# A change to a kernel

A Trainium2 kernel in Tile for eight cores. Each change is traced through the code before it is run; then its result is given, and at the end why.

## The inputs

From the reference program:

~~~python
D_MODEL = 1024
BATCH = 1
SEQ = 1024
DEPTH = 1
HEAD_DIM = 64
N_HEADS_A = 8
N_KV_A = 2
GQA_GROUP = N_HEADS_A // N_KV_A
N_HEADS_B = 8
WIDTH_A = N_HEADS_A * HEAD_DIM
WIDTH_B = N_HEADS_B * HEAD_DIM
KV_WIDTH_A = N_KV_A * HEAD_DIM
IN_WIDTH = WIDTH_A + 2 * KV_WIDTH_A + 3 * WIDTH_B
D_FF = 2816
CONV_WIDTH = 3
GRID_W = 64
ROPE_THETA = 10000.0
ROPE_AXIS_DIM = HEAD_DIM // 2
Q_BLOCK = 128
DIL_BLOCK = 64
DILATED_PATTERNS = ((128, 1), (512, 4), (2048, 16))
NORM_EPS = 1e-6
NEG_INF = -1e30
kernel_name = "hybrid_gqa_axialrope_dilated_alibi_convffn"
_drawn_inputs = setup_float32
def setup_float32(seed: int = 0) -> dict:
    key = jax.random.key(0)
    ks = jax.random.split(key, 16)
    f32 = jnp.float32
    def gain(k, n):
        return 1.0 + 0.05 * jax.random.normal(k, (n,), f32)
    return {
        "x": jax.random.normal(ks[0], (BATCH, SEQ, D_MODEL), f32),
        "norm1_g": gain(ks[1], D_MODEL),
        "w_in": jax.random.normal(ks[2], (D_MODEL, IN_WIDTH), f32) * D_MODEL ** -0.5,
        "qa_norm_g": gain(ks[3], HEAD_DIM),
        "ka_norm_g": gain(ks[4], HEAD_DIM),
        "qb_norm_g": gain(ks[5], HEAD_DIM),
        "kb_norm_g": gain(ks[6], HEAD_DIM),
        "outa_norm_g": gain(ks[7], WIDTH_A),
        "outb_norm_g": gain(ks[8], WIDTH_B),
        "w_out": jax.random.normal(ks[9], (WIDTH_A + WIDTH_B, D_MODEL), f32) * (WIDTH_A + WIDTH_B) ** -0.5,
        "norm2_g": gain(ks[10], D_MODEL),
        "w_up": jax.random.normal(ks[11], (D_MODEL, 2 * D_FF), f32) * D_MODEL ** -0.5,
        "conv_w": jax.random.normal(ks[12], (CONV_WIDTH, 2 * D_FF), f32) * CONV_WIDTH ** -0.5,
        "conv_b": 0.02 * jax.random.normal(ks[13], (2 * D_FF,), f32),
        "w_down": jax.random.normal(ks[14], (D_FF, D_MODEL), f32) * D_FF ** -0.5,
    }
def setup_float32(seed=0):
    import zlib
    import numpy as np
    out = dict(_drawn_inputs(seed))
    spreads = {}
    factors = {'conv_b': 4.717}
    for name, (base, spread) in spreads.items():
        noise = np.random.default_rng([zlib.crc32(name.encode()), seed]).standard_normal(out[name].shape)
        drawn = base * np.exp(spread * noise) if base else spread * noise
        out[name] = __import__('jax').numpy.asarray(drawn.astype(out[name].dtype))
    for name, factor in factors.items():
        out[name] = (out[name] * factor).astype(out[name].dtype)
    return out
def setup_inputs():
    return {k: jnp.asarray(v).astype(jnp.bfloat16) for k, v in setup_float32(0).items()}
~~~

## The kernel

This version passes the check below. Parts that the changes do not touch are left out, as marked.

~~~python
import contextlib
import numpy as np
import concourse.bass as bass
from concourse import mybir
BF = mybir.dt.bfloat16
F32 = mybir.dt.float32
I32 = mybir.dt.int32
A = mybir.AluOpType
AF = mybir.ActivationFunctionType
AX = mybir.AxisListType
ET = mybir.EngineType
EPS = 1e-6
NEG = -1e30
LIMIT = 0x41A00000
GRP = [list(range(8))]
def input_shard_spec():
    return {}
def _bf16(a):
    return np.ascontiguousarray(a.astype(mybir.dt.np(BF)))
def _tables():
    rows = 1024 // 64
    row = np.repeat(np.arange(rows, dtype=np.float32), 64)
    col = np.tile(np.arange(64, dtype=np.float32), rows)
    inv = (np.float32(10000.0) ** (-np.arange(0, 32, 2, dtype=np.float32) / 32)).astype(np.float32)
    ar, ac = row[:, None] * inv[None], col[:, None] * inv[None]
    cr, sr, cc, sc = np.cos(ar), np.sin(ar), np.cos(ac), np.sin(ac)
    C = np.concatenate([cr, cr, cc, cc], 1)
    S = np.concatenate([-sr, sr, -sc, sc], 1)
    cs = np.stack([C, S], 1).reshape(8, 128, 2, 64).transpose(1, 2, 0, 3)
    p = np.arange(128)[:, None]
    b = np.zeros((8, 128, 640), np.float64)
    for h in range(8):
        slope = 2.0 ** (-(h + 1))
        d = np.arange(256)[None] - 64 - p
        b[h, :, :256] = np.where(np.abs(d) <= 64, -slope * np.abs(d), NEG)
        for i in range(3):
            d = np.arange(128)[None] + 128 * (1 - i) - p
            m = (np.abs(d) <= 64).astype(np.float64) + (d % 4 == 0)
            b[h, :, 256 + 128 * i : 384 + 128 * i] = np.where(
                m > 0, -slope * 4 * np.abs(d) + np.log(np.maximum(m, 1)), NEG
            )
    return _bf16(cs), _bf16(b), _bf16(np.exp(b)), _bf16(np.eye(128))
def kernel(tc, ins, outs):
    nc = tc.nc
    V, S, G, T = nc.vector, nc.scalar, nc.gpsimd, nc.tensor
# ... lines 46 to 50 left out
    es = contextlib.ExitStack()
    def sbp(st, name, side="left", bufs=1):
        return st.enter_context(tc.sbuf_pool(name=name, bufs=bufs, side=side, reuse_waits="tile"))
    def psp(st, name, side="left", bufs=1):
        return st.enter_context(tc.psum_pool(name=name, bufs=bufs, side=side, reuse_waits="tile"))
    with es:
        cst = sbp(es, "cst")
        wts = sbp(es, "wts")
        ident = cst.tile([128, 128], BF, name="ident")
        vecT = cst.tile([128, 4, 44], F32, name="vecT")
        taps = cst.tile([128, 11, 4, 3], BF, name="taps")
        gT = cst.tile([128, 3, 8], F32, name="gT")
        blk = cst.tile([128, 128], BF, name="blk")
        onesD = cst.tile([128, 128], BF, name="onesD")
        epsc = cst.tile([128, 1], F32, name="epsc")
        send = [cst.tile([128, 8, 66 + 2 * h], BF, name=f"send{h}") for h in range(2)]
        recv = [cst.tile([128, 8, 66 + 2 * h], BF, name=f"recv{h}") for h in range(2)]
        xown = [cst.tile([128, 8, 66 + 2 * h], BF, name=f"xown{h}") for h in range(2)]
        wout = wts.tile([128, 8, 1024], BF, name="wout")
        wup = [wts.tile([128, 8, 2, 256], BF, name=f"wup{i}") for i in range(11)]
        ea = contextlib.ExitStack()
        att = sbp(ea, "att", "right")
        pap = sbp(ea, "pap", "right", 3)
        eb = contextlib.ExitStack()
        p1 = sbp(eb, "p1")
        wk = sbp(eb, "wk", bufs=2)
        vec = p1.tile([44, 4, 128], BF, name="vec")
        vg = p1.tile([8, 3, 128], BF, name="vg")
        gq = p1.tile([128, 4, 64], BF, name="gq")
        x_sb = p1.tile([128, 8, 1024], BF, name="x_sb")
        w_sb = p1.tile([128, 8, 6, 64], BF, name="w_sb")
        tab = p1.tile([128, 2, 8, 64], BF, name="tab")
        xT = p1.tile([128, 8, 1028], BF, name="xT")
        ropeC = p1.tile([128, 8, 2, 64], BF, name="ropeC")
        ropeS = p1.tile([128, 8, 2, 64], BF, name="ropeS")
        gsw = p1.tile([128, 2, 64], BF, name="gsw")
        ebt = att.tile([128, 640], BF, name="ebt")
        bias = att.tile([128, 640], BF, name="bias")
        def loadx(t0, n=1):
            nc.sync.dma_start(
                out=x_sb[:, t0 : t0 + n, :],
                in_=ins["x"][0, 128 * t0 : 128 * (t0 + n), :].rearrange("(t p) d -> p t d", p=128),
            )
        loadx(0)
        S.dma_start(out=ident[:], in_=d_id[:])
        S.dma_start(out=vg[0:8, 0, :], in_=ins["norm1_g"].rearrange("(j p) -> j p", p=128))
# ... lines 97 to 118 left out
        G.dma_start(out=vg[0:8, 1, :], in_=ins["norm2_g"].rearrange("(j p) -> j p", p=128))
        G.dma_start(out=vg[0:8, 2, 0:64], in_=ins["outa_norm_g"].rearrange("(j p) -> j p", p=64))
        G.dma_start(out=vg[0:8, 2, 64:128], in_=ins["outb_norm_g"].rearrange("(j p) -> j p", p=64))
        G.dma_start(out=vec[0:44, 0:3, :], in_=ins["conv_w"].rearrange("w (j p) -> j w p", p=128))
        G.dma_start(out=vec[0:44, 3, :], in_=ins["conv_b"].rearrange("(j p) -> j p", p=128))
# ... lines 124 to 140 left out
        with ea:
            cc = ec.enter_context(tc.collective(replica_groups=GRP, shared_outs=[recv[0][:], recv[1][:]], sems=2))
            qTA = att.tile([65, 1024], BF, name="qTA")
            kTA = att.tile([65, 1024], BF, name="kTA")
            qTB = att.tile([65, 1024], BF, name="qTB")
            kTB = att.tile([65, 1024], BF, name="kTB")
            vv = att.tile([128, 8, 4, 64], BF, name="vv")
            vB4 = att.tile([128, 8, 128], BF, name="vB4")
            msx = p1.tile([128, 8], F32, name="msx")
            cab = att.tile([128, 2], F32, name="cab")
            cmx = att.tile([128, 1], F32, name="cmx")
            gab = p1.tile([128, 4, 64], F32, name="gab")
            gmx = p1.tile([128, 4], F32, name="gmx")
            gB = p1.tile([128, 64], BF, name="gB")
            gBT = att.tile([128, 1], F32, name="gBT")
# ... lines 156 to 161 left out
            with contextlib.ExitStack() as ep:
# ... lines 163 to 165 left out
                def small(src, rows, n):
                    ps = pt_.tile([128, 8, 128], BF, name="psT", tag="psT")
                    for s in range(n):
                        T.transpose(ps[:, s, 0:rows], src[0:rows, s, :], ident[0:rows, 0:rows])
                    return ps[:, 0:n, 0:rows]
# ... lines 171 to 181 left out
                ps = pt_.tile([128, 8, 128], BF, name="psT", tag="psT")
# ... lines 183 to 192 left out
                for tp in range(4):
# ... lines 194 to 208 left out
                    psP = pj.tile([128, 2, 512], F32, name="psP")
                    for u in range(2):
                        t = t0 + u
                        psT = pt_.tile([128, 8, 128], BF, name="psT", tag="psT")
# ... lines 213 to 219 left out
                        scr = wk.tile([128, 1024], BF, name="scr")
# ... lines 221 to 229 left out
                    mm = wk.tile([128, 2, 5], F32, name="mm")
                    e2 = wk.tile([128, 2], F32, name="e2")
                    m4 = wk.tile([128, 2, 4], F32, name="m4")
                    sq = wk.tile([128, 2, 256], BF, name="sq")
# ... lines 234 to 241 left out
                    r5 = wk.tile([128, 2, 5], F32, name="r5")
                    S.activation(r5[:], mm[:], AF.Exp, scale=-0.5)
                    qn = wk.tile([128, 2, 2, 2, 64], BF, name="qn")
# ... lines 245 to 250 left out
                    V.tensor_tensor(
                        vv[:, t0 : t0 + 2, 0:4:3, :],
                        psP[:, :, 256:384].rearrange("p u (h d) -> p u h d", d=64),
                        r5[:, :, 4:5].unsqueeze(3).to_broadcast([128, 2, 2, 64]),
                        A.mult,
                    )
                    t1 = wk.tile([128, 4, 64], BF, name="t1")
                    t2 = wk.tile([128, 4, 64], BF, name="t2")
                    qa = qn[:, :, :, 0, :].rearrange("p u n d -> p (u n) d")
                    G.tensor_tensor(t1[:], qa, ropeC[:, t0 : t0 + 2].rearrange("p u n d -> p (u n) d"), A.mult)
                    hv = lambda ap: ap.rearrange("p u (b h i) -> p u b h i", b=2, h=2)
                    for h in range(2):
                        V.tensor_tensor(
# ... lines 264 to 267 left out
                        )
                    V.tensor_tensor(qa, t1[:], t2[:], A.add)
                    psq = pq.tile([128, 2, 2, 128], BF, name="psq")
                    for u in range(2):
                        for n in range(2):
                            T.transpose(psq[:, n, u, :], qn[:, u, n].rearrange("p a d -> p (a d)"), ident[:])
                    cs = slice(256 * tp, 256 * tp + 256)
                    S.copy(qTA[0:64, cs], psq[0:64, 0].rearrange("p t c -> p (t c)"))
                    S.copy(qTB[0:64, cs], psq[64:128, 0].rearrange("p t c -> p (t c)"))
                    V.tensor_copy(kTA[0:64, cs], psq[0:64, 1].rearrange("p t c -> p (t c)"))
                    V.tensor_scalar(
                        kTB[0:64, cs], psq[64:128, 1].rearrange("p t c -> p (t c)"), gBT[64:128, 0:1], None, A.mult
                    )
                V.tensor_copy(gT[:, 1:3, :], small(vg[:, 1:3, :], 8, 2))
                V.tensor_copy(vecT[:], small(vec[:], 44, 4))
                for w in range(3):
                    V.tensor_copy(
                        taps[:, :, :, w].rearrange("p i (g j) -> p g i j", g=2),
                        vecT[:, w, :].rearrange("p (g i j) -> p g i j", g=2, j=2),
                    )
                for h in range(2):
                    V.tensor_copy(xown[h][:], xT[:, :, bass.ds(pidv * 64 + 512 * h, 66 + 2 * h)])
            eb.close()
            dr = ea.enter_context(tc.tile_pool(name="dr", bufs=1, space=bass.MemoryType.DRAM))
            dvb = dr.tile([1024, 64], BF, name="dvb")
# ... lines 293 to 302 left out
            wdn = ffl.tile([128, 22, 1024], BF, name="wdn")
            wd = ins["w_down"].rearrange("(j p) n -> p j n", p=128)
            for j in range(22):
                for c in range(2):
                    nc.sync.dma_start(out=wdn[:, j, 512 * c : 512 * c + 512], in_=wd[:, j, 512 * c : 512 * c + 512])
            ptl = psp(es, "ptl", bufs=2)
            NT = [64, 65]
            NW = [66, 67]
            x1 = [ffl.tile([128, 8, 66 + 2 * h], BF, name=f"x1{h}") for h in range(2)]
            hT = [ffl.tile([128, 8, 66 + 2 * h], BF, name=f"hT{h}") for h in range(2)]
            sq1 = ffl.tile([128, 8, 68], BF, name="sq1")
            xg = ffl.tile([128, 8, 68], BF, name="xg")
            mixn = ffl.tile([128, 8, 68], BF, name="mixn")
            rr = [ffl.tile([128, 68], BF, name=f"rr{i}") for i in range(2)]
            rf = [ffl.tile([128, 68], F32, name=f"rf{i}") for i in range(4)]
            def rstd(h, ps, out):
                W = NW[h]
                if h == 0:
                    S.activation(rf[0][:, 0:W], ps[:, 0:W], AF.Ln, bias=epsc[:])
                    S.activation(out[:, 0:W], rf[0][:, 0:W], AF.Exp, scale=-0.5)
                    return
                a, b, y, c = [t[:, 0:W] for t in rf]
                V.tensor_scalar(a, ps[:, 0:W], EPS, None, A.add)
                V.tensor_scalar(b.bitcast(I32), a.bitcast(I32), 1, None, A.logical_shift_right)
                V.tensor_scalar(y.bitcast(I32), b.bitcast(I32), -1.0, float(0x5F3759DF), A.mult, A.add)
                for it in range(3):
                    V.tensor_tensor(b, y, y, A.mult)
                    V.scalar_tensor_tensor(c, b, -0.5, a, A.mult, A.mult)
                    V.scalar_tensor_tensor(y if it < 2 else out[:, 0:W], c, 1.5, y, A.add, A.mult)
            def gain(k):
                return lambda n: gT[:, k, :].unsqueeze(2).to_broadcast([128, 8, n])
            def bank():
                return ptl.tile([128, 512], F32, name="pt", tag="pt")
            def tail(h):
                W = NW[h]
                rv = recv[h][:, :, 0:W]
                V.tensor_tensor(sq1[:, :, 0:W], rv, rv, A.mult)
                (G if h else V).tensor_tensor(xg[:, :, 0:W], rv, gain(2)(W), A.mult)
                ps = bank()
                for k in range(8):
                    T.matmul(ps[:, 0:W], blk[:], sq1[:, k, 0:W], start=(k == 0), stop=(k == 7))
                rstd(h, ps, rr[0])
                V.tensor_tensor(mixn[:, :, 0:W], xg[:, :, 0:W], rr[0][:, 0:W].unsqueeze(1).to_broadcast([128, 8, W]), A.mult)
                for m0 in range(0, 8, 4):
                    px = bank()
                    pv = px[:, 0 : 4 * W].rearrange("p (m w) -> p m w", m=4)
                    for i in range(4):
                        m = m0 + i
                        for k in range(8):
                            T.matmul(pv[:, i, :], wout[:, k, 128 * m : 128 * m + 128], mixn[:, k, 0:W], start=(k == 0), stop=(k == 7))
                    V.tensor_tensor(x1[h][:, m0 : m0 + 4, 0:W], pv, xown[h][:, m0 : m0 + 4, 0:W], A.add)
                    xv = x1[h][:, m0 : m0 + 4, 0:W]
                    V.tensor_tensor(sq1[:, m0 : m0 + 4, 0:W], xv, xv, A.mult)
                ps = bank()
                for k in range(8):
                    T.matmul(ps[:, 0:W], onesD[:], sq1[:, k, 0:W], start=(k == 0), stop=(k == 7))
                V.tensor_tensor(xg[:, :, 0:W], x1[h][:, :, 0:W], gain(1)(W), A.mult)
                rstd(h, ps, rr[1])
                V.tensor_tensor(hT[h][:, :, 0:W], xg[:, :, 0:W], rr[1][:, 0:W].unsqueeze(1).to_broadcast([128, 8, W]), A.mult)
            kr = kTB[:].rearrange("d (m r) -> d r m", r=4)
            qr = qTB[:].rearrange("d (m r) -> d r m", r=4)
            WIN = [
                [(1, 0, 0), (2, 0, 256), (0, 1, 0), (3, 1, 192), (4, 1, 384)],
                [(5, 0, 0), (6, 0, 256), (7, 1, 0), (4, 1, 192), (3, 1, 384)],
            ]
            def span(h, t):
                lo, hi = max(128 * t - 64, 512 * h, 0), min(128 * t + 192, 512 * h + 512)
                return lo, hi, lo - 128 * t + 64
            mx = att.tile([128, 24], F32, name="mx")
            mxb = att.tile([128, 24], BF, name="mxb")
            rb = att.tile([1, 1024], F32, name="rb")
            rc = att.tile([128, 2, 512], F32, name="rc")
            po = psp(ea, "po", "right", 1)
            pS = psp(ea, "pS", "right", 2)
            def attention(h, slow, hooks={}):
                q0 = 512 * h
                oA = po.tile([128, 512], F32, name="oA", tag="oA") if not slow else oAB[0]
                oB = po.tile([128, 512], F32, name="oB", tag="oB") if not slow else oAB[1]
                started = [False]
                nB = [0]
                def pvb(out, lhsT, rhs):
                    nB[0] += 1
                    T.matmul(out, lhsT, rhs, start=not started[0], stop=(nB[0] == 13), skip_group_check=True)
                    started[0] = True
                def a_scores(tp):
                    ps = pS.tile([128, 2, 512], F32, name="ps", tag="ps")
                    for u in range(2):
                        t = 2 * tp + u
                        T.matmul(ps[:, u, :], kTA[:, 128 * t : 128 * t + 128], qTA[:, q0 : q0 + 512], start=True, stop=True)
                    PA = pap.tile([128, 2, 512], BF, name="P", tag="P")
                    S.activation(PA[:], ps[:], AF.Exp)
                    return PA
                def a_values(tp, PA):
                    for u in range(2):
                        t = 2 * tp + u
                        T.matmul(
                            oA[:],
                            vv[:, t, 0:2, :].rearrange("p a d -> p (a d)"),
                            PA[:, u, :],
                            start=(t == 0),
                            stop=(t == 7),
                        )
                def b1_scores(_):
                    ps = pS.tile([128, 2, 512], F32, name="ps", tag="ps")
# ... lines 407 to 412 left out
                    P = pap.tile([128, 2, 512], BF, name="P", tag="P")
# ... lines 414 to 426 left out
                    return P
                def b1_values(_, P):
                    for t, bk, off in WIN[h]:
                        lo, hi, _e = span(h, t)
                        pvb(oB[:, lo - q0 : hi - q0], vv[:, t, 2:4, :].rearrange("p a d -> p (a d)"), P[:, bk, off : off + hi - lo])
                def b2_scores(_):
                    ps = pS.tile([128, 2, 512], F32, name="ps", tag="ps")
                    e0 = 256 + 128 * (1 - h)
                    for r in range(4):
                        for a in range(2):
                            o = ps[:, r // 2, 256 * (r % 2) + 128 * a : 256 * (r % 2) + 128 * a + 128]
                            T.matmul(
                                o, kr[:, r, 128 * a : 128 * a + 128], qr[:, r, 128 * h : 128 * h + 128], start=True, stop=not slow
                            )
                            if slow:
                                T.matmul(o, ident[:], bias[:, e0 + 128 * a : e0 + 128 * a + 128], start=False, stop=True)
                    P = pap.tile([128, 2, 512], BF, name="P", tag="P")
                    S.activation(P[:], ps[:], AF.Exp)
                    if not slow:
                        f = lambda ap: ap.rearrange("p b (r c) -> p (b r) c", r=2)
                        V.tensor_tensor(f(P[:]), f(P[:]), ebt[:, e0 : e0 + 256].unsqueeze(1).to_broadcast([128, 4, 256]), A.mult)
                    return P
                def b2_values(_, P):
                    ov = oB[:].rearrange("p (m r) -> p r m", r=4)
                    for r in range(4):
                        for a in range(2):
                            c = 256 * (r % 2) + 128 * a
                            pvb(ov[:, r, :], vB4[:, 2 * r + a, :], P[:, r // 2, c : c + 128])
                steps = [
                    (a_scores, a_values, 0),
                    (a_scores, a_values, 1),
# ... lines 458 to 460 left out
                    (a_scores, a_values, 3),
                ]
                held = []
                for n, (sc, va, i) in enumerate(steps):
                    held.append((va, i, sc(i)))
                    if n in hooks:
                        hooks[n]()
                    if len(held) > 2:
                        f, i2, P = held.pop(0)
                        f(i2, P)
                for f, i2, P in held:
                    f(i2, P)
                return oA, oB
            def maxima():
                nc.sync.dma_start(out=bias[:], in_=d_bias[bass.ds(pid, 1), :, :].rearrange("o p f -> (o p) f"))
                for t in range(8):
                    ps = pS.tile([128, 2, 512], F32, name="ps", tag="ps")
                    for u in range(2):
                        T.matmul(
                            ps[:, u, :], qTA[0:64, 128 * t : 128 * t + 128], kTA[0:64, 512 * u : 512 * u + 512], start=True, stop=True
                        )
                    V.reduce_max(mx[:, t : t + 1], ps[:].rearrange("p a b -> p (a b)"), AX.X)
                    pb = pS.tile([128, 2, 512], F32, name="ps", tag="ps")
                    lo, hi = max(128 * t - 64, 0), min(128 * t + 192, 1024)
                    e0 = lo - 128 * t + 64
                    n = hi - lo
                    T.matmul(pb[:, 0, 0:n], qTB[0:64, 128 * t : 128 * t + 128], kTB[0:64, lo:hi], start=True, stop=False)
                    T.matmul(pb[:, 0, 0:n], ident[:], bias[:, e0 : e0 + n], start=False, stop=True)
                    r, a = t // 2, t % 2
                    T.matmul(pb[:, 1, 0:256], qr[0:64, r, 128 * a : 128 * a + 128], kr[0:64, r, :], start=True, stop=False)
                    for b in range(2):
                        i = 1 - (b - a)
                        T.matmul(
                            pb[:, 1, 128 * b : 128 * b + 128],
                            ident[:],
                            bias[:, 256 + 128 * i : 384 + 128 * i],
                            start=False,
                            stop=True,
                        )
                    V.reduce_max(mx[:, 8 + t : 9 + t], pb[:, 0, 0:n], AX.X)
                    V.reduce_max(mx[:, 16 + t : 17 + t], pb[:, 1, 0:256], AX.X)
                V.tensor_copy(mxb[:], mx[:])
                rows = []
                for i in range(3):
                    pr = pS.tile([128, 2, 512], F32, name="ps", tag="ps")
                    row = pr[0:1].rearrange("p a b -> p (a b)")
                    for t in range(8):
                        T.matmul(row[:, 128 * t : 128 * t + 128], mxb[:, 8 * i + t : 8 * i + t + 1], ident[:], start=True, stop=True)
                    if i == 0:
                        S.mul(qTA[64:65, :], row, -1.0)
                    elif i == 1:
                        S.copy(rb[:], row)
                    else:
                        rv = rb[:].rearrange("o (m r) -> o r m", r=4)
                        V.tensor_tensor(rv, rv, row.rearrange("o (r m) -> o r m", r=4), A.max)
                        S.mul(qTB[64:65, :], rb[:], -1.0)
            def divide(h, oAB):
                oA, oB = oAB
                for (o, ol, oo) in ((oB, 0, 64), (oA, 64, 0)):
                    n = 0 if oo == 0 else 1
                    dst = rc[oo : oo + 64, n, :]
                    S.activation(dst, o[ol : ol + 64, :], AF.Ln)
                    S.activation(dst, dst, AF.Exp, scale=-1.0)
                    V.tensor_tensor(
                        send[h][oo : oo + 64, :, 2:66],
                        o[oo : oo + 64, :].rearrange("p (t c) -> p t c", c=64),
                        dst.rearrange("p (t c) -> p t c", c=64),
                        A.mult,
                    )
                s = send[h]
                V.tensor_copy(s[:, 1:8, 0:2], s[:, 0:7, 64:66])
                if h:
                    V.tensor_copy(s[:, 0, 0:2], send[0][:, 7, 64:66])
                    V.tensor_copy(s[:, 0:7, 66:68], s[:, 1:8, 2:4])
            def exchange(h):
                inc = cc.remote_dma_broadcast_einops(
                    recv[h][:], send[h][:], remote_sem=cc.sems[h], rearrange="R p S f -> S p R f"
                )
                cc.wait_inc(cc.sems[h], inc, acquire=[recv[h][:]])
            oAB = oAB0 = attention(0, False)
            with tc.If(creg > LIMIT, preferred_fallthrough_block=False):
                maxima()
                attention(0, True)
            def first():
                divide(0, oAB0)
                exchange(0)
            oAB = attention(1, False, {1: first})
            tail(0)
            with tc.If(creg > LIMIT, preferred_fallthrough_block=False):
                attention(1, True)
            divide(1, oAB)
            exchange(1)
        ec.close()
        ffr = sbp(es, "ffr", "right")
        fw = sbp(es, "fw", "right", 3)
        act = [ffr.tile([128, 22, 64 + h], BF, name=f"act{h}") for h in range(2)]
        yT = ffr.tile([128, 8, 65], BF, name="yT")
        osb = [ffr.tile([65, 1024], BF, name=f"osb{h}") for h in range(2)]
        pu = psp(es, "pu", "right", 3)
        pd = psp(es, "pd", "right", 1)
        def up(h, i):
            W, n = NW[h], NT[h]
            ps = pu.tile([128, 512], F32, name="pu", tag="pu")
            pv = ps[:, 0 : 4 * W].rearrange("p (g j w) -> p g j w", g=2, j=2)
            for j in range(2):
                for g in range(2):
                    for k in range(8):
                        T.matmul(
                            pv[:, g, j, :], wup[i][:, k, g, 128 * j : 128 * j + 128], hT[h][:, k, 0:W], start=(k == 0), stop=(k == 7)
                        )
            u = fw.tile([128, 4, W], BF, name="u", tag="u")
            S.copy(u[:], ps[:, 0 : 4 * W].rearrange("p (c w) -> p c w", c=4))
            m = fw.tile([128, 4, 3, n], BF, name="m", tag="m")
            ua = u[:]
            win = bass.AP(ua.tensor, ua.offset, [ua.ap[0], [W, 4], [1, 3], [1, n]])
            V.tensor_tensor(m[:], win, taps[:, i].unsqueeze(3).to_broadcast([128, 4, 3, n]), A.mult)
            c = fw.tile([128, 4, n], BF, name="c", tag="c")
            V.tensor_tensor(c[:], m[:, :, 0, :], m[:, :, 1, :], A.add)
            V.tensor_tensor(c[:], c[:], m[:, :, 2, :], A.add)
            ge = fw.tile([128, 2, n], BF, name="ge", tag="ge")
            for j in range(2):
                b = 2 * i + j
                S.activation(ge[:, j], c[:, j], AF.Gelu_apprx_tanh, bias=vecT[:, 3, b : b + 1])
            cv = fw.tile([128, 2, n], BF, name="cv", tag="cv")
            b = 22 + 2 * i
            G.tensor_tensor(cv[:], c[:, 2:4], vecT[:, 3, b : b + 2].unsqueeze(2).to_broadcast([128, 2, n]), A.add)
            G.tensor_tensor(act[h][:, 2 * i : 2 * i + 2, :], cv[:], ge[:], A.mult)
        d0 = pd.tile([128, 8, 64], F32, name="d0")
        d1 = pd.tile([128, 2, 512], F32, name="d1")
        dv = [[d0[:, m, :] for m in range(8)], [d1[:, m // 4, 65 * (m % 4) : 65 * (m % 4) + 65] for m in range(8)]]
        def down(h, j, m0=0, m1=8):
            for m in range(m0, m1):
                first = j == 0 and (m == 0 or (h == 1 and m == 4))
                T.matmul(
                    dv[h][m], wdn[:, j, 128 * m : 128 * m + 128], act[h][:, j, :], start=first, stop=(j == 21), skip_group_check=True
                )
        def finish_rows(h, c):
            n = NT[h]
            src = d0[:, 4 * c : 4 * c + 4, :] if h == 0 else d1[:, c, 0:260].rearrange("p (m w) -> p m w", m=4)
            V.tensor_tensor(yT[:, 4 * c : 4 * c + 4, 0:n], src, x1[h][:, 4 * c : 4 * c + 4, 1 : 1 + n], A.add)
            ps = bank().bitcast(BF) if False else ptl.tile([128, 1024], BF, name="ptb", tag="pt")
            for i in range(4):
                T.transpose(ps[0:n, 128 * i : 128 * i + 128], yT[:, 4 * c + i, 0:n], ident[:])
            S.copy(osb[h][0:n, 512 * c : 512 * c + 512], ps[0:n, 0:512])
        tail(1)
        for i in range(11):
            up(0, i)
        for i in range(11):
            up(1, i)
            down(0, 2 * i)
            down(0, 2 * i + 1)
        all0 = wout[0:64]
        all1 = [wup[c][0:65].rearrange("p k g n -> p k (g n)") for c in range(2)]
        out = outs[0][0]
        with tc.collective(replica_groups=GRP, shared_outs=[all0, all1[0], all1[1]], sems=3) as c2:
            def gather(dst, src, i):
                inc = c2.remote_dma_broadcast_einops(dst, src, remote_sem=c2.sems[i], repeat="R p f -> S p R f")
                c2.wait_inc(c2.sems[i], inc, acquire=[dst])
            finish_rows(0, 0)
            finish_rows(0, 1)
            gather(all0, osb[0][0:64, :], 0)
            nc.sync.dma_start(out=out[0:63, :], in_=all0[1:64, 0, :])
            nc.sync.dma_start(out=out[63:511, :].rearrange("(r p) d -> p r d", p=64), in_=all0[:, 1:8, :])
            for c in range(2):
                for j in range(22):
                    down(1, j, 4 * c, 4 * c + 4)
                finish_rows(1, c)
                cs = slice(512 * c, 512 * c + 512)
                gather(all1[c], osb[1][0:65, cs], 1 + c)
                nc.sync.dma_start(out=out[511:512, cs], in_=all1[c][0:1, 0, :])
                nc.sync.dma_start(out=out[512:1024, cs].rearrange("(r p) d -> p r d", p=64), in_=all1[c][1:65, :, :])
~~~

## The check

Each version is built for the chip and then run in the instruction-level simulator with its race detector on. The run must end, and the outputs must be finite and agree with the reference within bounds. A version can fail by a data race, a semaphore race, a deadlock, NaN or inf, wrong values, a read of memory that it has not written, or a refusal by the build. The simulator fills memory that was never written with NaN and refuses most reads of bytes that still belong to an earlier tile. Tile gives a tile its slot at its first write; tiles of one tag take their slots in the order in which the code first writes them, while other ready work may be reordered; a deadlock over slots is found when the kernel is built.

## Change 1, to the kernel above

~~~diff
--- before.py
+++ after.py
@@ -58,7 +58,7 @@
         wts = sbp(es, "wts")
         ident = cst.tile([128, 128], BF, name="ident")
         vecT = cst.tile([128, 4, 44], F32, name="vecT")
-        taps = cst.tile([128, 11, 4, 3], BF, name="taps")
+        taps = cst.tile([128, 11, 4, 3, 33], BF, name="taps")
         gT = cst.tile([128, 3, 8], F32, name="gT")
         blk = cst.tile([128, 128], BF, name="blk")
         onesD = cst.tile([128, 128], BF, name="onesD")
@@ -281,10 +281,12 @@
                 V.tensor_copy(gT[:, 1:3, :], small(vg[:, 1:3, :], 8, 2))
                 V.tensor_copy(vecT[:], small(vec[:], 44, 4))
                 for w in range(3):
-                    V.tensor_copy(
-                        taps[:, :, :, w].rearrange("p i (g j) -> p g i j", g=2),
-                        vecT[:, w, :].rearrange("p (g i j) -> p g i j", g=2, j=2),
-                    )
+                    for g in range(2):
+                        for j in range(2):
+                            G.tensor_copy(
+                                taps[:, :, 2 * g + j, w, :],
+                                vecT[:, w, 22 * g + j : 22 * g + 22 : 2].unsqueeze(2).to_broadcast([128, 11, 33]),
+                            )
                 for h in range(2):
                     V.tensor_copy(xown[h][:], xT[:, :, bass.ds(pidv * 64 + 512 * h, 66 + 2 * h)])
             eb.close()
@@ -306,8 +308,8 @@
                 for c in range(2):
                     nc.sync.dma_start(out=wdn[:, j, 512 * c : 512 * c + 512], in_=wd[:, j, 512 * c : 512 * c + 512])
             ptl = psp(es, "ptl", bufs=2)
-            NT = [64, 65]
-            NW = [66, 67]
+            NT = [64, 66]
+            NW = [66, 68]
             x1 = [ffl.tile([128, 8, 66 + 2 * h], BF, name=f"x1{h}") for h in range(2)]
             hT = [ffl.tile([128, 8, 66 + 2 * h], BF, name=f"hT{h}") for h in range(2)]
             sq1 = ffl.tile([128, 8, 68], BF, name="sq1")
@@ -323,8 +325,7 @@
                     return
                 a, b, y, c = [t[:, 0:W] for t in rf]
                 V.tensor_scalar(a, ps[:, 0:W], EPS, None, A.add)
-                V.tensor_scalar(b.bitcast(I32), a.bitcast(I32), 1, None, A.logical_shift_right)
-                V.tensor_scalar(y.bitcast(I32), b.bitcast(I32), -1.0, float(0x5F3759DF), A.mult, A.add)
+                V.tensor_scalar(y.bitcast(I32), a.bitcast(I32), -0.5, float(0x5F3759DF), A.mult, A.add)
                 for it in range(3):
                     V.tensor_tensor(b, y, y, A.mult)
                     V.scalar_tensor_tensor(c, b, -0.5, a, A.mult, A.mult)
@@ -333,30 +334,36 @@
                 return lambda n: gT[:, k, :].unsqueeze(2).to_broadcast([128, 8, n])
             def bank():
                 return ptl.tile([128, 512], F32, name="pt", tag="pt")
-            def tail(h):
+            def tail1(h):
                 W = NW[h]
                 rv = recv[h][:, :, 0:W]
+                E = G if h else V
                 V.tensor_tensor(sq1[:, :, 0:W], rv, rv, A.mult)
-                (G if h else V).tensor_tensor(xg[:, :, 0:W], rv, gain(2)(W), A.mult)
+                E.tensor_tensor(xg[:, :, 0:W], rv, gain(2)(W), A.mult)
                 ps = bank()
                 for k in range(8):
                     T.matmul(ps[:, 0:W], blk[:], sq1[:, k, 0:W], start=(k == 0), stop=(k == 7))
                 rstd(h, ps, rr[0])
                 V.tensor_tensor(mixn[:, :, 0:W], xg[:, :, 0:W], rr[0][:, 0:W].unsqueeze(1).to_broadcast([128, 8, W]), A.mult)
-                for m0 in range(0, 8, 4):
-                    px = bank()
-                    pv = px[:, 0 : 4 * W].rearrange("p (m w) -> p m w", m=4)
-                    for i in range(4):
-                        m = m0 + i
-                        for k in range(8):
-                            T.matmul(pv[:, i, :], wout[:, k, 128 * m : 128 * m + 128], mixn[:, k, 0:W], start=(k == 0), stop=(k == 7))
-                    V.tensor_tensor(x1[h][:, m0 : m0 + 4, 0:W], pv, xown[h][:, m0 : m0 + 4, 0:W], A.add)
-                    xv = x1[h][:, m0 : m0 + 4, 0:W]
-                    V.tensor_tensor(sq1[:, m0 : m0 + 4, 0:W], xv, xv, A.mult)
+            def tail2(h, m0):
+                W = NW[h]
+                px = bank()
+                pv = px[:, 0 : 4 * W].rearrange("p (m w) -> p m w", m=4)
+                for i in range(4):
+                    m = m0 + i
+                    for k in range(8):
+                        T.matmul(pv[:, i, :], wout[:, k, 128 * m : 128 * m + 128], mixn[:, k, 0:W], start=(k == 0), stop=(k == 7))
+                V.tensor_tensor(x1[h][:, m0 : m0 + 4, 0:W], pv, xown[h][:, m0 : m0 + 4, 0:W], A.add)
+                xv = x1[h][:, m0 : m0 + 4, 0:W]
+                V.tensor_tensor(sq1[:, m0 : m0 + 4, 0:W], xv, xv, A.mult)
+                (G if h else V).tensor_tensor(
+                    xg[:, m0 : m0 + 4, 0:W], xv, gT[:, 1, m0 : m0 + 4].unsqueeze(2).to_broadcast([128, 4, W]), A.mult
+                )
+            def tail3(h):
+                W = NW[h]
                 ps = bank()
                 for k in range(8):
                     T.matmul(ps[:, 0:W], onesD[:], sq1[:, k, 0:W], start=(k == 0), stop=(k == 7))
-                V.tensor_tensor(xg[:, :, 0:W], x1[h][:, :, 0:W], gain(1)(W), A.mult)
                 rstd(h, ps, rr[1])
                 V.tensor_tensor(hT[h][:, :, 0:W], xg[:, :, 0:W], rr[1][:, 0:W].unsqueeze(1).to_broadcast([128, 8, W]), A.mult)
             kr = kTB[:].rearrange("d (m r) -> d r m", r=4)
@@ -374,10 +381,10 @@
             rc = att.tile([128, 2, 512], F32, name="rc")
             po = psp(ea, "po", "right", 1)
             pS = psp(ea, "pS", "right", 2)
-            def attention(h, slow, hooks={}):
+            def attention(h, slow, hooks={}, oAB=None):
                 q0 = 512 * h
-                oA = po.tile([128, 512], F32, name="oA", tag="oA") if not slow else oAB[0]
-                oB = po.tile([128, 512], F32, name="oB", tag="oB") if not slow else oAB[1]
+                oA = po.tile([128, 512], F32, name="oA", tag="oA") if not oAB else oAB[0]
+                oB = po.tile([128, 512], F32, name="oB", tag="oB") if not oAB else oAB[1]
                 started = [False]
                 nB = [0]
                 def pvb(out, lhsT, rhs):
@@ -461,15 +468,17 @@
                     (a_scores, a_values, 3),
                 ]
                 held = []
-                for n, (sc, va, i) in enumerate(steps):
-                    held.append((va, i, sc(i)))
+                def values():
+                    n, f, i, P = held.pop(0)
+                    f(i, P)
                     if n in hooks:
                         hooks[n]()
+                for n, (sc, va, i) in enumerate(steps):
+                    held.append((n, va, i, sc(i)))
                     if len(held) > 2:
-                        f, i2, P = held.pop(0)
-                        f(i2, P)
-                for f, i2, P in held:
-                    f(i2, P)
+                        values()
+                while held:
+                    values()
                 return oA, oB
             def maxima():
                 nc.sync.dma_start(out=bias[:], in_=d_bias[bass.ds(pid, 1), :, :].rearrange("o p f -> (o p) f"))
@@ -537,46 +546,65 @@
                     recv[h][:], send[h][:], remote_sem=cc.sems[h], rearrange="R p S f -> S p R f"
                 )
                 cc.wait_inc(cc.sems[h], inc, acquire=[recv[h][:]])
-            oAB = oAB0 = attention(0, False)
+            man = lambda *e: tc.manual_schedule(engines=set(e))
+            oAB = attention(0, False)
             with tc.If(creg > LIMIT, preferred_fallthrough_block=False):
                 maxima()
-                attention(0, True)
-            def first():
-                divide(0, oAB0)
+                attention(0, True, oAB=oAB)
+            with man(ET.PE, ET.Activation, ET.DVE):
+                divide(0, oAB)
                 exchange(0)
-            oAB = attention(1, False, {1: first})
-            tail(0)
-            with tc.If(creg > LIMIT, preferred_fallthrough_block=False):
-                attention(1, True)
-            divide(1, oAB)
-            exchange(1)
+                def after3():
+                    tail1(0)
+                    tail2(0, 0)
+                oAB = attention(1, False, {3: after3, 4: lambda: tail2(0, 4)})
+                with tc.If(creg > LIMIT, preferred_fallthrough_block=False):
+                    attention(1, True, oAB=oAB)
+                divide(1, oAB)
+                exchange(1)
+                tail3(0)
         ec.close()
         ffr = sbp(es, "ffr", "right")
         fw = sbp(es, "fw", "right", 3)
-        act = [ffr.tile([128, 22, 64 + h], BF, name=f"act{h}") for h in range(2)]
-        yT = ffr.tile([128, 8, 65], BF, name="yT")
-        osb = [ffr.tile([65, 1024], BF, name=f"osb{h}") for h in range(2)]
+        act = [ffr.tile([128, 22, 64 + 2 * h], BF, name=f"act{h}") for h in range(2)]
+        yT = ffr.tile([128, 8, 66], BF, name="yT")
+        osb = [ffr.tile([66, 1024], BF, name=f"osb{h}") for h in range(2)]
         pu = psp(es, "pu", "right", 3)
         pd = psp(es, "pd", "right", 1)
+        held = {}
         def up(h, i):
             W, n = NW[h], NT[h]
             ps = pu.tile([128, 512], F32, name="pu", tag="pu")
-            pv = ps[:, 0 : 4 * W].rearrange("p (g j w) -> p g j w", g=2, j=2)
-            for j in range(2):
-                for g in range(2):
+            pv = ps[:, 0 : 4 * W].rearrange("p (c w) -> p c w", c=4)
+            for g in range(2):
+                for j in range(2):
                     for k in range(8):
                         T.matmul(
-                            pv[:, g, j, :], wup[i][:, k, g, 128 * j : 128 * j + 128], hT[h][:, k, 0:W], start=(k == 0), stop=(k == 7)
+                            pv[:, 2 * g + j, :],
+                            wup[i][:, k, g, 128 * j : 128 * j + 128],
+                            hT[h][:, k, 0:W],
+                            start=(k == 0),
+                            stop=(k == 7),
                         )
             u = fw.tile([128, 4, W], BF, name="u", tag="u")
-            S.copy(u[:], ps[:, 0 : 4 * W].rearrange("p (c w) -> p c w", c=4))
+            S.copy(u[:], pv)
             m = fw.tile([128, 4, 3, n], BF, name="m", tag="m")
             ua = u[:]
-            win = bass.AP(ua.tensor, ua.offset, [ua.ap[0], [W, 4], [1, 3], [1, n]])
-            V.tensor_tensor(m[:], win, taps[:, i].unsqueeze(3).to_broadcast([128, 4, 3, n]), A.mult)
+            q = n // 2
+            win = bass.AP(ua.tensor, ua.offset, [ua.ap[0], [W, 4], [1, 3], [q, 2], [1, q]])
+            V.tensor_tensor(
+                m[:].rearrange("p c t (r n) -> p c t r n", r=2),
+                win,
+                taps[:, i, :, :, 0:q].unsqueeze(3).to_broadcast([128, 4, 3, 2, q]),
+                A.mult,
+            )
             c = fw.tile([128, 4, n], BF, name="c", tag="c")
             V.tensor_tensor(c[:], m[:, :, 0, :], m[:, :, 1, :], A.add)
             V.tensor_tensor(c[:], c[:], m[:, :, 2, :], A.add)
+            held[h, i] = c
+        def glu(h, i):
+            n = NT[h]
+            c = held.pop((h, i))
             ge = fw.tile([128, 2, n], BF, name="ge", tag="ge")
             for j in range(2):
                 b = 2 * i + j
@@ -587,45 +615,63 @@
             G.tensor_tensor(act[h][:, 2 * i : 2 * i + 2, :], cv[:], ge[:], A.mult)
         d0 = pd.tile([128, 8, 64], F32, name="d0")
         d1 = pd.tile([128, 2, 512], F32, name="d1")
-        dv = [[d0[:, m, :] for m in range(8)], [d1[:, m // 4, 65 * (m % 4) : 65 * (m % 4) + 65] for m in range(8)]]
+        dv = [[d0[:, m, :] for m in range(8)], [d1[:, m // 4, 66 * (m % 4) : 66 * (m % 4) + 66] for m in range(8)]]
         def down(h, j, m0=0, m1=8):
             for m in range(m0, m1):
                 first = j == 0 and (m == 0 or (h == 1 and m == 4))
                 T.matmul(
                     dv[h][m], wdn[:, j, 128 * m : 128 * m + 128], act[h][:, j, :], start=first, stop=(j == 21), skip_group_check=True
                 )
-        def finish_rows(h, c):
+        def rows(h, m0, m1):
             n = NT[h]
-            src = d0[:, 4 * c : 4 * c + 4, :] if h == 0 else d1[:, c, 0:260].rearrange("p (m w) -> p m w", m=4)
-            V.tensor_tensor(yT[:, 4 * c : 4 * c + 4, 0:n], src, x1[h][:, 4 * c : 4 * c + 4, 1 : 1 + n], A.add)
-            ps = bank().bitcast(BF) if False else ptl.tile([128, 1024], BF, name="ptb", tag="pt")
-            for i in range(4):
-                T.transpose(ps[0:n, 128 * i : 128 * i + 128], yT[:, 4 * c + i, 0:n], ident[:])
-            S.copy(osb[h][0:n, 512 * c : 512 * c + 512], ps[0:n, 0:512])
-        tail(1)
-        for i in range(11):
-            up(0, i)
-        for i in range(11):
-            up(1, i)
-            down(0, 2 * i)
-            down(0, 2 * i + 1)
+            src = d0[:, m0:m1, :] if h == 0 else d1[:, m0 // 4, 0:264].rearrange("p (m w) -> p m w", m=4)[:, m0 % 4 : (m1 - 1) % 4 + 1]
+            V.tensor_tensor(yT[:, m0:m1, 0:n], src, x1[h][:, m0:m1, 1 : 1 + n], A.add)
+            ps = ptl.tile([128, 1024], BF, name="ptb", tag="pt")
+            w = 128 * (m1 - m0)
+            for m in range(m0, m1):
+                T.transpose(ps[0:n, 128 * (m - m0) : 128 * (m - m0) + 128], yT[:, m, 0:n], ident[:])
+            S.copy(osb[h][0:n, 128 * m0 : 128 * m1], ps[0:n, 0:w])
+        M = (ET.PE, ET.Activation, ET.DVE, ET.Pool)
+        out = outs[0][0]
+        with man(*M):
+            for i in range(11):
+                up(0, i)
+                if i:
+                    glu(0, i - 1)
+                if i == 3:
+                    tail1(1)
+                if i in (5, 6):
+                    tail2(1, 4 * (i - 5))
+                if i == 8:
+                    tail3(1)
+            up(1, 0)
+            glu(0, 10)
+            for i in range(11):
+                if i:
+                    up(1, i)
+                    glu(1, i - 1)
+                down(0, 2 * i)
+                down(0, 2 * i + 1)
+            glu(1, 10)
         all0 = wout[0:64]
-        all1 = [wup[c][0:65].rearrange("p k g n -> p k (g n)") for c in range(2)]
-        out = outs[0][0]
-        with tc.collective(replica_groups=GRP, shared_outs=[all0, all1[0], all1[1]], sems=3) as c2:
+        all1 = [wup[c][0:66].rearrange("p k g n -> p k (g n)") for c in range(3)]
+        with tc.collective(replica_groups=GRP, shared_outs=[all0] + all1, sems=4) as c2, man(*M):
             def gather(dst, src, i):
                 inc = c2.remote_dma_broadcast_einops(dst, src, remote_sem=c2.sems[i], repeat="R p f -> S p R f")
                 c2.wait_inc(c2.sems[i], inc, acquire=[dst])
-            finish_rows(0, 0)
-            finish_rows(0, 1)
-            gather(all0, osb[0][0:64, :], 0)
-            nc.sync.dma_start(out=out[0:63, :], in_=all0[1:64, 0, :])
-            nc.sync.dma_start(out=out[63:511, :].rearrange("(r p) d -> p r d", p=64), in_=all0[:, 1:8, :])
-            for c in range(2):
+            CH = [(0, 4), (4, 6), (6, 8)]
+            for c, (m0, m1) in enumerate(CH):
                 for j in range(22):
-                    down(1, j, 4 * c, 4 * c + 4)
-                finish_rows(1, c)
-                cs = slice(512 * c, 512 * c + 512)
-                gather(all1[c], osb[1][0:65, cs], 1 + c)
-                nc.sync.dma_start(out=out[511:512, cs], in_=all1[c][0:1, 0, :])
-                nc.sync.dma_start(out=out[512:1024, cs].rearrange("(r p) d -> p r d", p=64), in_=all1[c][1:65, :, :])
+                    down(1, j, m0, m1)
+                    if c == 0 and j == 5:
+                        rows(0, 0, 4)
+                        rows(0, 4, 8)
+                        gather(all0, osb[0][0:64, :], 0)
+                        nc.sync.dma_start(out=out[63:511, :].rearrange("(r p) d -> p r d", p=64), in_=all0[:, 1:8, :])
+                        nc.sync.dma_start(out=out[0:63, :], in_=all0[1:64, 0, :])
+                rows(1, m0, m1)
+                cs = slice(128 * m0, 128 * m1)
+                dst = all1[c][:, :, 0 : 128 * (m1 - m0)]
+                gather(dst, osb[1][0:66, cs], 1 + c)
+                nc.sync.dma_start(out=out[512:1024, cs].rearrange("(r p) d -> p r d", p=64), in_=dst[1:65])
+                S.dma_start(out=out[511:512, cs], in_=dst[0:1, 0, :])
~~~

### Trace

1. Hunks in order.
   - `taps` grows from `[128,11,4,3]` to `[128,11,4,3,33]` BF. It is filled by 12 Pool copies.
   - `NT`/`NW` for h=1 become 66/68.
   - `rstd` loses the shift.
   - `tail` splits into `tail1/2/3`, touching `sq1`, `xg`, `mixn`, `rr` and tag `pt`.
   - `attention` takes `oAB`, and hooks now run after values.
   - The middle section sits under `manual_schedule`.
   - `act`, `yT` and `osb` widen to 66. `up` splits off `glu` through `held`.
   - `d1` slices become 66 wide. `finish_rows` becomes `rows(h,m0,m1)`.
   - The last collective has four sems and a third target, `wup[2]`.

2. Are all taps written, in the right order? The old source index was 22g+2i+j. The new source is `vecT[:, w, 22 * g + j : 22 * g + 22 : 2]`. For g=0,j=0 it takes 0,2..20; for g=0,j=1 it takes 1,3..21; for g=1,j=1 it takes 23..43. Each has 11 entries, written at `2 * g + j`. `vecT` and `taps` are both SBUF, so Pool may run this; the Trainium skill's PSUM page bars Pool from PSUM only.

3. The new multiply for h=1: n=66, q=33. `win` has steps [68,4],[1,3],[33,2],[1,33], so its last element in a channel is 2+33+32=67, inside 68. For h=0: q=32, last 2+32+31=65, inside 66. The taps operand has steps 99, 33, 0, 1; since 99=3·33, the first two join into [33,12]. `win`'s last two dims join, and `m` is contiguous. Each operand can be stated in three free dims, so no new rank is forced.

4. Does width 68 read bytes nobody wrote? `recv[1]`, `xown[1]`, `x1[1]` and `hT[1]` are all `66 + 2 * h` = 68 wide. `xown` was already copied at full 68 width: core 7 reads 960..1027 of `xT`, which has 1028. `exchange` already sent all 68 columns. `divide` writes 66:68 for blocks 0..6; block 7's edge is initialised in omitted lines. On core 7, column 67 feeds only row 65 of the result (center 66 plus tap 2). The output DMAs take `dst[1:65]` and `dst[0:1]`, so row 65 never leaves. Matmul columns are independent, and in the transpose column 65 becomes row 65 alone.

5. `rstd`: y is now bits(a)·(-0.5)+0x5F3759DF. For a=1 that is about 1.597e9−0.533e9=1.064e9, positive int32. The VectorE page of the Trainium skill says integers compute in fp32, exact only below 2^24. The error is therefore some tens of bit-units, a relative error near 1e-5, and three Newton steps follow. The old form rounded the same way. `b` is first written inside the loop, before `c` reads it.

6. Tail buffers. For h=0, `tail1` writes `xg` and `mixn` reads it; only then does `tail2(0,0)` overwrite `xg[:,0:4]`, and `tail2(0,4)` the rest. `tail3` reads complete `sq1` and `xg`. `tail3(0)` stands before `up(0,0)`, and `tail1(1)` comes after `up(0,3)`, so the shared buffers are not crossed. `tail3(1)` at i=8 precedes `up(1,0)`. Pool's `xg` inputs are SBUF.

7. Hooks: six steps. Pops occur at n=2,3,4,5 for steps 0..3, then the while loop pops 4 and 5. Hook 3 thus runs after values 3, at n=5, and hook 4 after values 4. Both fire once. `values` uses `attention`'s local list; the later dict `held` is another scope.

8. Can program order now hang? `divide(0)` reads `oA/oB` before `attention(1)` first writes the same single slots. `tail1(0)` makes its engines wait for `recv[0]`, but each core's `exchange(0)` precedes that point and needs nothing later. Hence no cross-core cycle. PSUM here: po 2, pS 4, ptl 2 banks, eight in all.

9. `up`/`glu`: at `up(0,3)`, `c` slot 0 is needed and `glu(0,0)` ran after `up(0,1)`. At most two `c` tiles are live of three. `up(1,0)` then `glu(0,10)` have distinct keys. `down(0,20)` and `down(0,21)` follow `glu(0,10)`; `down(1,*)` follows `glu(1,10)`. PSUM: pu 3, pd 1+2, ptl 2, again eight.

10. PSUM accumulation of `d1`: four slices of 66 fill 264 of 512 columns. Chunk (4,6) starts with m=4,j=0, `start=True`. Chunk (6,8) never sets start. The PSUM page of the Trainium skill says a first matmul clears bits for the whole bank on the quadrants it writes; M=128 covers all four. Columns of m=6 and 7 stay clear until their j=0, so they overwrite, then accumulate. `rows(1,4,6)` reads bank 1 before chunk three writes it; Tile serialises same-bank accesses of two engines within a tensor.

11. `rows` slices: (0,4) gives 0:4, (4,6) gives 0:2, (6,8) gives 2:4. `rows(0,...)` reads `d0` after 22 j's. Each transpose writes `[66,128]`, at most 512 bf16 columns of 1024.

12. Gathers: targets are `wout`, `wup[0..2]`, opened after every `up` and `tail2`, their last readers. Four sems each carry one increment set. `dst` is 512, 256, 256 wide, matching `osb` slices 0:512, 512:768, 768:1024. Rows map as before: token 511 is row 0 of rank 0, tokens 512.. are rows 1..64. The ACT-issued store waits for its own gather, which was issued earlier.

13. Space, in bytes per partition, printed tiles padded to 32. wts 106496; cst 16768 (taps 8736); p1 48896; wk 10624; att 25344; pap 6144. If every pool were reserved whole at once: 214272, against about 208 KiB.

14. That sum needs correcting. `mx`, `mxb`, `rb`, `rc` (8352) and all `P` tiles (6144) are first written after `eb.close()`. Slots are given at first write, so live bytes while p1 exists are 214272−14496=199776. After it: 106496+16768+31488 plus ffl 54080 gives 208832, about 4,000 under. Omitted tiles are not counted. If pool extents are fixed whole, the build could refuse; the printed lines do not establish that.

15. Weighing: no certain fault was met on data, ordering or slots. The riskiest new access is the 68-column read on core 7, closed by stores limited to `dst[1:65]`. The remaining doubts are SBUF space and the builder's limits on the wide operand. The expectation is that this version passes.

Verdict before the run: it passes the check (chance of passing: 73 in 100).

### Result

The version was refused by the build.

~~~text
ValueError: Not enough space for pool "wk" with 10.375 kb per partition, max_allocated=0 in MemoryType.SB. There was 8.96875 kb per partition left
Pool allocated at kernel.py:63
~~~

## Trying a fix

Steps 13 and 14 found the total, but step 14 discounted it. Pools are reserved whole: `wk` needs 10.375 kb (10624 bytes), 9184 remain, 1440 short, mostly through `taps`' 8448 extra bytes. `rc` uses only half of each slice, so folding it frees 2048 without shrinking `taps`.

~~~diff
--- before.py
+++ after.py
@@ -379,5 +379,5 @@
             mxb = att.tile([128, 24], BF, name="mxb")
             rb = att.tile([1, 1024], F32, name="rb")
-            rc = att.tile([128, 2, 512], F32, name="rc")
+            rc = att.tile([128, 512], F32, name="rc")
             po = psp(ea, "po", "right", 1)
             pS = psp(ea, "pS", "right", 2)
@@ -527,6 +527,5 @@
                 oA, oB = oAB
                 for (o, ol, oo) in ((oB, 0, 64), (oA, 64, 0)):
-                    n = 0 if oo == 0 else 1
-                    dst = rc[oo : oo + 64, n, :]
+                    dst = rc[oo : oo + 64, :]
                     S.activation(dst, o[ol : ol + 64, :], AF.Ln)
                     S.activation(dst, dst, AF.Exp, scale=-1.0)
~~~

The two halves of `divide` use partitions 64:128 and 0:64, so they cannot overwrite each other in a folded `rc`. `att` shrinks by 2048 bytes, leaving 608 spare after `wk`. The later `ffl` phase gains the same 2048 bytes. Remaining risks are left-out tiles in that phase, the wide `taps` operand and the manual schedule, none of which the first build reached. Chance of passing: 70 in 100.

The patched version passed the check.

The run confirms that the smaller `att` lets the build place `wk`, and that `divide` stays correct with both halves in one slice; the patched version was not run on a chip. The try says that the first build reached none of the remaining risks, but the printed message does not show this: its sum already counts `rc`, declared after `eb.close()`, so the build had read at least that far. The patch cures the fault and keeps the whole change. It gives up no printed data: each half of the old `rc` was written on one slice only. Another place, untested, is `rc` moved to `ffl`. The line that opens `ffl` is left out, but its 54080 bytes would not fit beside `p1`, so it must open after `eb.close()`.

## Why change 1 failed

The limit is about 208 KiB of SBUF per partition, from the Trainium skill's SBUF page. Each pool takes its full extent while it is open: for each tag its largest tile times its `bufs`, whenever they are first written. That rule is read from the refusal's numbers: the printed tiles of the other five pools, late ones included, come to 203648 bytes, which leaves about 9,200, and the message reports 9184. Without the late tiles `wk` would have fitted. Before the change `taps` took 264 bytes, padded 288, and by the same sums about 7008 bytes were spare with `wk` placed.

On a chip. The build refuses this version, so no program exists and nothing reaches a chip.

The trace in hindsight. Step 13 had the fault: its printed tiles alone were already about 1,400 over, and unprinted tiles could only add. Step 14 withdrew it by subtracting tiles "first written after `eb.close()`". It let a slot given at first write also delay the pool's claim on space, and left the other case as an "if". First write places a tile inside its pool; it does not shrink the pool.

The printed code pointed that way: `att` and `pap` are opened on `ea` before `p1` and `wk` on `eb`, and `ea` outlives `eb`, so with `cst` and `wts` all six extents stand together. Step 14's second total, 208832 after `eb.close()`, recounts correctly but is not the tight moment. Step 15 then reduced the overrun to a remaining doubt.

Two slips change nothing: `wup[2]` is the fourth target of the last collective, not a third (step 1), and the transposes of `rows(0, ...)` write 64 rows, not 66 (step 11). The patched version kept the wide operand of step 3, the manual schedule and the 68-column width, and it passed, so the check found no second fault behind the first.

To carry over. When a change enlarges a tile in a long-lived pool, add up the full padded extents of every pool open at once, including tiles declared or first written later. A printed sum already over the limit is a refusal.
